# A change to a kernel

A Trainium2 kernel in raw Bass. Each change is traced through the code before it is run; then its result is given, and at the end why.

## The inputs

From the reference program:

~~~python
D_MODEL = 1024
BATCH = 1
SEQ = 512
DEPTH = 2
GRID_W = 64
CTX_LEN = 256
EPS = 1e-6
F32 = jnp.float32
A_HEADS = 4
A_HEAD_DIM = 64
A_WIDTH = A_HEADS * A_HEAD_DIM
A_CHUNK = 128
B_HEADS = 8
B_NOPE = 64
B_ROPE = 32
B_QK = B_NOPE + B_ROPE
B_V = 64
B_WIDTH = B_HEADS * B_V
B_Q_RANK = 256
B_KV_RANK = 128
B_QBLOCK = 128
ROPE_THETA = 10000.0
C_HEADS = 4
C_DK = 64
C_DV = 64
C_KWIDTH = C_HEADS * C_DK
C_WIDTH = C_HEADS * C_DV
C_CHUNK = 64
D_MIX = A_WIDTH + B_WIDTH + C_WIDTH
IN_SPLITS = (A_WIDTH, A_WIDTH, B_Q_RANK, B_KV_RANK, B_ROPE, C_KWIDTH, C_KWIDTH, C_KWIDTH, C_WIDTH, C_WIDTH)
D_IN = sum(IN_SPLITS)
SPLIT_IDX = tuple(sum(IN_SPLITS[:i + 1]) for i in range(len(IN_SPLITS) - 1))
P_HEADS = 8
P_KEY_DIM = 256
P_N_KEYS = 128
P_N_EXPERTS = P_N_KEYS * P_N_KEYS
P_TOPK = 16
P_TOKEN_BLOCK = 128
kernel_name = 'hybrid_dit_gmlp_mla_hgrn2_peer'
_drawn_inputs = setup_inputs
def setup_inputs(seed: int = 0) -> dict:
    key = jax.random.key(seed)
    ks = jax.random.split(key, 26)
    def nrm(k, shape, scale=1.0):
        return jax.random.normal(k, shape, dtype=F32) * scale
    def gain(k, shape):
        return 1.0 + 0.02 * jax.random.normal(k, shape, dtype=F32)
    return {
        'x': nrm(ks[0], (BATCH, SEQ, D_MODEL)),
        'c': nrm(ks[1], (BATCH, D_MODEL)),
        'ctx': nrm(ks[2], (BATCH, CTX_LEN, D_MODEL)),
        'c_ctx': nrm(ks[3], (D_MODEL,)),
        'ln1_w': gain(ks[4], (DEPTH, D_MODEL)),
        'ln2_w': gain(ks[5], (DEPTH, D_MODEL)),
        'w_mod': nrm(ks[6], (DEPTH, D_MODEL, 6 * D_MODEL), 0.5 * D_MODEL ** -0.5),
        'b_mod': nrm(ks[7], (DEPTH, 6 * D_MODEL), 0.02),
        'w_in': nrm(ks[8], (DEPTH, D_MODEL, D_IN), D_MODEL ** -0.5),
        'w_out': nrm(ks[9], (DEPTH, D_MIX, D_MODEL), D_MIX ** -0.5),
        'a_norm_w': gain(ks[10], (DEPTH, A_WIDTH)),
        'a_w_s': nrm(ks[11], (DEPTH, A_HEADS, A_CHUNK, A_CHUNK), A_CHUNK ** -0.5),
        'a_b_s': gain(ks[12], (DEPTH, A_HEADS, A_CHUNK)),
        'b_q_norm_w': gain(ks[13], (DEPTH, B_Q_RANK)),
        'b_w_uq': nrm(ks[14], (DEPTH, B_Q_RANK, B_HEADS * B_QK), B_Q_RANK ** -0.5),
        'b_kv_norm_w': gain(ks[15], (DEPTH, B_KV_RANK)),
        'b_w_ukv': nrm(ks[16], (DEPTH, B_KV_RANK, B_HEADS * (B_NOPE + B_V)), B_KV_RANK ** -0.5),
        'b_q_head_norm_w': gain(ks[17], (DEPTH, B_QK)),
        'b_k_head_norm_w': gain(ks[18], (DEPTH, B_QK)),
        'c_lb_logits': nrm(ks[19], (DEPTH, 2, C_KWIDTH)),
        'c_out_norm_w': gain(ks[20], (DEPTH, C_DV)),
        'p_w_q': nrm(ks[21], (DEPTH, D_MODEL, P_HEADS * P_KEY_DIM), D_MODEL ** -0.5),
        'p_sub_keys': nrm(ks[22], (DEPTH, P_HEADS, 2, P_N_KEYS, P_KEY_DIM // 2), (P_KEY_DIM // 2) ** -0.5),
        'p_u': nrm(ks[23], (DEPTH, P_N_EXPERTS, D_MODEL), D_MODEL ** -0.5),
        'p_v': nrm(ks[24], (DEPTH, P_N_EXPERTS, D_MODEL), 1.0),
    }
def setup_inputs(seed=0):
    import zlib
    import numpy as np
    out = dict(_drawn_inputs(seed))
    spreads = {}
    factors = {'a_norm_w': 2.968,
     'a_b_s': 3.076,
     'b_q_norm_w': 7.634,
     'b_kv_norm_w': 4.848,
     'b_q_head_norm_w': 7.867,
     'b_k_head_norm_w': 6.51,
     'c_out_norm_w': 3.658}
    for name, (base, spread) in spreads.items():
        noise = np.random.default_rng([zlib.crc32(name.encode()), seed]).standard_normal(out[name].shape)
        drawn = base * np.exp(spread * noise) if base else spread * noise
        out[name] = __import__('jax').numpy.asarray(drawn.astype(out[name].dtype))
    for name, factor in factors.items():
        out[name] = (out[name] * factor).astype(out[name].dtype)
    return out
~~~

## The kernel

This version passes the check below. Parts that the changes do not touch are left out, as marked.

~~~python
from collections import defaultdict
from contextlib import ExitStack
import numpy as np
import concourse.bass as bass
from concourse import mybir
P = 128
DEPTH = 2
D = 1024
KD = D // P
NCTX, NLAT = 256, 512
T = NCTX + NLAT
NTT = T // P
# ... lines 13 to 40 left out
LAYER_TILES = IN_TILES + OUT_TILES + WQ_TILES + EXPERT_TILES
# ... lines 42 to 71 left out
def route_order(layer):
    whole = [s // P for s, n in GATHERED[layer] if n == P]
    return whole + list(range(DENSE[layer][0] // P, NTT))
# ... lines 75 to 95 left out
def build_program(nc, mod_pairs, mod_tiles, tiles, x_in, consts, params, bmod, cond, cond_rows, arow, aws, bw, keys, lblog, rope, expert_pairs, rows0, rows1, gates, out):
# ... lines 97 to 124 left out
    psum_A_full = semaphore("psum_A_full")
# ... lines 126 to 144 left out
    av_squared = semaphore("av_squared")
    a_sums = semaphore("a_sums")
# ... lines 147 to 190 left out
    x_added = semaphore("x_added")
    keys_landed = semaphore("keys_landed")
    q_ready = semaphore("q_ready")
    cand_raw = semaphore("cand_raw")
    cand_exp = semaphore("cand_exp")
    sel_ready = semaphore("sel_ready")
    sel_copied = semaphore("sel_copied")
    ab_ready = semaphore("ab_ready")
    ab_spread = semaphore("ab_spread")
    lookup_ready = semaphore("lookup_ready")
    picks_full = semaphore("picks_full")
    keys_turned = semaphore("keys_turned")
    oh_ready = semaphore("oh_ready")
    oh_first = semaphore("oh_first")
    oh_last = semaphore("oh_last")
    oh_distance = semaphore("oh_distance")
    oh_passed = semaphore("oh_passed")
    gates_full = semaphore("gates_full")
    gelu_ready = semaphore("gelu_ready")
    w_ready = semaphore("w_ready")
    out_stored = semaphore("out_stored")
    at = [((nc.sbuf_base + 31) // 32) * 32]
    def place(name, shape, dt=F32, offset=None):
        size = int(np.prod(shape[1:])) * 4
        if offset is None:
            offset = at[0]
            at[0] += (size + 31) // 32 * 32
        return nc.alloc_sbuf_tensor_at(name, shape, dt, offset=offset)
    xT = place("xT", [P, KD, T])
    raw = place("raw", [P, RAW, D])
    SH = at[0]
    split_hi = place("split_hi", [P, SPLIT, KD, P], F32R)
    split_lo = place("split_lo", [P, SPLIT, KD, P], F32R)
    HB = at[0]
    h_hi = place("h_hi", [P, KD, T], F32R)
    h_lo = place("h_lo", [P, KD, T], F32R)
    CW = consts.shape[1]
    cst = place("cst", [P, CW])
    mod = place("mod", [P, DEPTH * MOD_TILES, 2])
    modA = place("modA", [P, DEPTH, 2, KD, 2])
    par = place("par", [P, DEPTH, NPAR])
    bm = place("bm", [P, DEPTH * MOD_TILES])
    lb = place("lb", [P, 8, 4])
    c_raw = place("c_raw", [P, KD, 2])
    small = place("small", [P, 160])
    first_key = place("first_key", [P, 4, 2])
    ident2 = place("ident2", [P, HALF])
    ident_b = nc.alloc_sbuf_tensor_at("ident_b", [P, P], BF16, offset=at[0])
    slots_b = nc.alloc_sbuf_tensor_at("slots_b", [P, TOPK], BF16, offset=at[0] + 2 * P)
    at[0] += 2 * P + 2 * TOPK
    RB = at[0]
    assert RB + 75520 <= nc.sbuf_usable_end, (RB + 75520, nc.sbuf_usable_end)
    def in_r(name, offset, shape, dt=F32):
        assert offset + int(np.prod(shape[1:])) * 4 <= nc.sbuf_usable_end - RB, name
        return place(name, shape, dt, RB + offset)
    o = [0]
    def const(w):
        o[0] += w
        return cst[:, o[0] - w:o[0]]
    ident, ones, bones, iota = const(P), const(P), const(P), const(P)
    iota16 = const(TOPK)
    masks = const(SLOTS * 64).rearrange("p (l t) -> p l t", l=SLOTS)
    resets = const(T + 1)
    assert o[0] == CW
    a_wsT = in_r("a_wsT", 71424, [P, 4, P])
    a_bias = in_r("a_bias", 73472, [P, 2, P])
    a_norm = in_r("a_norm", 74496, [P, 256])
    mod_w = [place("mod_w%d" % m, [P, 2, KD, P], F32, SH + 8192 * m) if m < 2 else
             in_r("mod_w%d" % m, 15360 + 8192 * (m - 2), [P, 2, KD, P]) for m in range(MOD_SLOTS)]
    sq = in_r("sq", 0, [P, 2, T])
    root = in_r("root", 6144, [P, T])
    tmp = in_r("tmp", 9216, [P, 2, T])
    av = in_r("av", 6144, [P, NTT, 256])
    bq = in_r("bq", 12288, [P, 2, T])
    bkv = in_r("bkv", 18432, [P, T])
    krx = in_r("krx", 21504, [P, 2, T])
    ci = in_r("ci", 27648, [P, NTT, 256])
    cq = in_r("cq", 33792, [P, 2, T])
    lf = in_r("lf", 39936, [P, 4, T])
    kk = in_r("kk", 52224, [P, 4, T])
    cb_f = in_r("cb_f", 0, [P, 2, T])
    cb_b = in_r("cb_b", 64512, [P, 2, T])
    cb = [cb_f[:, 0], cb_f[:, 1], cb_b[:, 0], cb_b[:, 1]]
    av_sq = in_r("av_sq", 12288, [P, NTT, 256])
    attm = in_r("attm", 70656, [P, 2, 2, SLOTS, 64])
    kk_sum = in_r("kk_sum", 6144, [P, 2, T])
    mixF = place("mixF", [P, KD, T], F32, HB)
    HL = HB + KD * T * 4
    au = place("au", [P, 2, T], F32, HB + 6144)
    cg = place("cg", [P, 2, T], F32, HB + 12288)
    states = place("states", [P, 4, NTT, P], F32, HL)
    khT = place("khT", [P, NTT, 4, P], F32, HL + 12288)
    lvls = (place("lvl0", [P, 2, NLB, P], F32, SH), place("lvl1", [P, 2, NLB, P], F32, SH + 8192),
            place("lvl2", [P, 2, NLB, P], F32, HL + 12288))
    def halves(ap, offset, m, step):
        return bass.AP(ap.tensor, ap.offset + offset, [list(ap.ap[0]), [2 * m, P // (2 * m)], [step, 2], [1, m]])
    o_sq = in_r("o_sq", 24576, [P, T])
    o_rt = in_r("o_rt", 70656, [P, T])
    w_uq = place("w_uq", [P, 2048 + 1024], F32, SH + 18432)
    bc = in_r("bc", 27648, [P, 4, T])
    pt = in_r("pt", 39936, [P, PT_SLOTS, 2, NLAT])
    vt = place("vt", [P, NTT, BH // 2, 3 * BV], F32, SH)
    qn = in_r("qn", 52224, [P, 2, T])
    kn = in_r("kn", 58368, [P, 2, T])
    q_sq = place("q_sq", [P, T], F32, HL + 18432)
    k_sq = place("k_sq", [P, T], F32, HL + 21504)
    q_raw = place("q_raw", [P, T], F32, HL)
    q_rot = place("q_rot", [P, T], F32, HL + 3072)
    k_raw = place("k_raw", [P, T], F32, HL + 6144)
    h_rt = place("h_rt", [P, 2, T], F32, HL + 9216)
    sums = in_r("sums", 64512, [P, 2, T])
    cond_r = place("cond_r", [P, 2, D], F32, SH + 18432)
    mod_prod = place("mod_prod", [P, D], F32, SH + 18432 + 8192)
    cond_late = in_r("cond_late", 0, [P, 2, D])
    prod_late = in_r("prod_late", 8192, [P, D])
    mod_sum = place("mod_sum", [P, MOD_OWN[0], 2], F32, SH + 18432 + 12288)
    mix_r = in_r("mix_r", 12288, [P, 2, T], F32R)
    keysT = in_r("keysT", 67328, [P, WQ_TILES, P])
    q_hp = in_r("q_hp", 8192, [P, 2, T])
    s_work = in_r("s_work", 14336, [P, NTT, P])
    sv = in_r("sv", 17408, [P, NTT, WQ_TILES, TOPK])
    si = in_r("si", 23552, [P, NTT, WQ_TILES, TOPK], U32)
    si_b = in_r("si_b", 29696, [P, NTT, WQ_TILES, TOPK], BF16)
    cand = in_r("cand", 35840, [P, PH, NCAND])
    lookup = in_r("lookup", 44032, [P, 2, P, TOPK], BF16)
    cand2 = in_r("cand2", 0, [P, PH, NCAND])
    code = in_r("code", 38400, [P, 4, PH * TOPK], U32)
    bests = in_r("bests", 52224, [P, 2, PH, TOPK])
    best_i = in_r("best_i", 53760, [P, PH, TOPK], U32)
    ab_i = in_r("ab_i", 54272, [P, 2, PH * TOPK], U32)
    ab_f = in_r("ab_f", 55296, [P, 2, PH * TOPK])
    gate = in_r("gate", 56320, [P, P])
    ident_nk = in_r("ident_nk", 56832, [P, P])
    idxT = in_r("idxT", 58112, [P, 3, T])
    distance = in_r("distance", 56320, [P, P])
    minus_gate = in_r("minus_gate", 49152, [P, T])
    onehot = in_r("onehot", 0, [P, 4, 2, 4, P])
    g_buf = in_r("g_buf", 16384, [P, 2, P, TB])
    pick_i = in_r("pick_i", 67328, [P, 2 * PICKS + HALF], U32)
    pick_g = in_r("pick_g", 68608, [P, 2 * PICKS + HALF])
    pick_w = in_r("pick_w", 69888, [P, 2 * PICKS + HALF])
    spare_i = in_r("spare_i", 70912, [P, HALF], U32)
    spare_g = in_r("spare_g", 71168, [P, HALF])
    h_wide = place("h_wide", [P, 2 * KD, T], F32, HB)
    y_tok = place("y_tok", [P, KD, T], F32, HL)
    y_last = in_r("y_last", 71424, [P, KD, P])
    def h_token(j):
        return h_wide[:, :, NCTX:NCTX + HALF] if j == 2 else h_wide[:, 0:KD, j * P:(j + 1) * P]
    def as_h(ap, j):
        return ap.rearrange("p (k t) -> p k t", t=HALF if j == 2 else P)
    def y_token(j):
        return y_last[:] if j == 2 else y_tok[:, :, j * P:(j + 1) * P]
    W_hi, W_lo, gel, g_in, rows = [], [], [], [], []
    for l in range(DEPTH):
        n, at_r = DENSE[l][1], 0
        for bufs, name, shape, dt in ((W_hi, "W_hi", [P, 2, n], F32R), (W_lo, "W_lo", [P, 2, n], F32R),
                                      (gel, "gel", [P, 2, n], F32), (g_in, "g_in", [P, 2, n // TB, 4 * TB], F32),
                                      (rows, "rows", [P, RINGS[l], 2 * D], F32)):
            bufs.append(in_r("%s%d" % (name, l), at_r, shape, dt))
            at_r += int(np.prod(shape[1:])) * 4
        assert at_r <= 67328
    psV = nc.alloc_psum_tensor("psV", [P, 4, 512], F32)
    psA = nc.alloc_psum_tensor("psA", [P, 4, 512], F32)
    def resident(q):
        return psV[:, q] if q < 4 else psA[:, q - 3]
    def y_bank(j, c):
        return psV[:, 0] if j == 2 else psA[:, 2 * j + c]
    IN0 = [l * LAYER_TILES for l in range(DEPTH)]
    OUT0 = [n + IN_TILES for n in IN0]
# ... lines 360 to 363 left out
    chunk_f = list(range(NTT))
    chunk_b = [1, 0] + list(range(NTT - 1, 1, -1))
# ... lines 366 to 381 left out
    def _(pe):
# ... lines 383 to 530 left out
        def hgrn(l):
            own = segs_of(l, False)
            for n in range(IN0[l], OUT0[l]):
                seen.n[raw_landed[n % RAW]] += 16
            pe.wait_ge(khat_ready, seen.upto(khat_ready))
            for tt in range(NTT):
# ... lines 537 to 543 left out
            for i in range(NTT - 1):
# ... lines 545 to 618 left out
        def attention(l):
# ... lines 620 to 668 left out
            def values(h, s, n, j, halves_):
                slot, pairs = seen.n[pt_used] % PT_SLOTS, (NTT if s else NCTX // P) // 2
# ... lines 671 to 684 left out
            for tt in range(NTT):
# ... lines 686 to 1009 left out
    def _(pool):
# ... lines 1011 to 1023 left out
        for l in range(DEPTH):
# ... lines 1025 to 1047 left out
            pool.wait_ge(sel_copied, seen.upto(sel_copied, NTT - DENSE[l][0] // P))
# ... lines 1049 to 1094 left out
                pool.wait_ge(w_ready, seen.upto(w_ready, 2))
                if s % 2 and s // 2 + 2 < NQUAD:
                    load_gates(s // 2 + 2)
            pool.wait_ge(x_ready, 3 + 2 * l)
            if l + 1 < DEPTH:
                a_weights(l + 1)
        pool.dma_start(out, xT[:, :, NCTX:T]).then_inc(out_stored, 16)
        pool.wait_ge(out_stored, 16)
    @block.scalar
    def _(act):
        seen = Counts()
        seen.n[psum_A_free] = 4
        A = nc.scalar.activation
        splits = [0]
        def split_to(end):
            while splits[0] < end:
                n = splits[0]
                splits[0] += 1
                if n % LAYER_TILES < PLAIN_TILES or n % 2 == 0:
                    act.wait_ge(raw_landed[n % RAW], seen.upto(raw_landed[n % RAW], 16))
                if n >= SPLIT:
                    act.wait_ge(tile_passed, seen.at(tile_passed, n - SPLIT + 1))
                A(split_hi[:, n % SPLIT].rearrange("p k n -> p (k n)"), raw[:, n % RAW, :], ACT.Copy).then_inc(hi_done, 1)
                act.wait_ge(hi_done, seen.upto(hi_done))
        def pair(f):
            return psA[:, f:f + 2, :].rearrange("p b n -> p (b n)")
        def square(k, t0):
            if k >= 2:
                act.wait_ge(sq_used, seen.upto(sq_used))
            A(sq[:, k % 2, t0:T], xT[:, k, t0:T], ACT.Square).then_inc(sq_ready, 1)
            act.wait_ge(sq_ready, seen.upto(sq_ready))
        def norm(l, which):
            segs = segs_of(l, which == 0)
            t0 = segs[-1][0]
            if which == 0:
                for k in range(KD):
                    square(k, t0)
            A(small[:, 152:153], EPS_COL, ACT.Ln)
            if which:
                act.wait_ge(x_ready, seen.upto(x_ready))
            f = seen.bank(psum_A_full)
            act.wait_ge(psum_A_full, seen.upto(psum_A_full, 2))
            for b, (s, n, _) in enumerate(segs):
                ins = A(root[:, s:s + n], psA[:, f + b, 0:n], ACT.Ln, bias=EPS_COL, scale=1.0 / D)
            ins.then_inc(psum_A_free, 2)
            act.wait_ge(psum_A_free, seen.upto(psum_A_free, 2))
            A(root[:, t0:T], root[:, t0:T], ACT.Exp, scale=-0.5).then_inc(root_ready, 1)
            act.wait_ge(root_ready, seen.upto(root_ready))
            for k in range(KD):
                act.wait_ge(tmp_ready, seen.upto(tmp_ready))
                for s, n, j in segs:
                    shift = mod[:, l * 48 + which * 24 + k, j:j + 1]
                    ins = A(h_hi[:, k, s:s + n], tmp[:, k % 2, s:s + n], ACT.Identity, bias=shift)
                ins.then_inc(hhi_ready, 1)
                act.wait_ge(hhi_ready, seen.upto(hhi_ready))
                if l == 0 and which == 0 and k in (1, 2):
                    split_to(k)
        def copy_pair(f, segs, fn, dst, rows=slice(0, P), src_rows=None, **kw):
            src_rows = src_rows or rows
            for b, (s, n, _) in enumerate(segs):
                ins = A(dst[rows, s:s + n], psA[src_rows, f + b, 0:n], fn, **kw)
            return ins
        def token_values(dst, segs):
            for s, n, _ in segs:
                f = seen.bank(psum_A_full)
                act.wait_ge(psum_A_full, seen.upto(psum_A_full, 2))
                A(dst[:, s // P:(s + n) // P, :].rearrange("p t c -> p (t c)"), pair(f)[:, 0:2 * n], ACT.Copy).then_inc(psum_A_free, 2)
                act.wait_ge(psum_A_free, seen.upto(psum_A_free, 2))
        def in_projection(l):
            own = segs_of(l, False)
            both = segs_of(l, True)
            for p in range(IN_TILES):
                split_to(min(IN0[l] + p + 4, OUT0[l]))
                if p in (4, 8):
                    token_values(av if p == 4 else ci, own if p == 4 else both)
                    if p == 8:
                        latent_root(0, own, 256)
                    if p == 4:
                        t0 = own[-1][0] // P
                        A(av_sq[:, t0:], av[:, t0:], ACT.Square).then_inc(av_squared, 1)
# ... lines 1175 to 1180 stand in the diff
                    continue
                f = seen.bank(psum_A_full)
                act.wait_ge(psum_A_full, seen.upto(psum_A_full, 2))
                if p < 4:
                    copy_pair(f, both, ACT.Sigmoid, lf[:, p])
                    ins = copy_pair(f, both, ACT.Sigmoid, kk[:, p], scale=-1.0)
                elif p < 8:
                    ins = copy_pair(f, own, ACT.Copy, bq[:, p - 6])
                elif p == 13:
                    act.wait_ge(bn_ready, seen.upto(bn_ready))
                    copy_pair(f, both, ACT.Copy, krx[:, 0], slice(64, 96))
                    ins = copy_pair(f, both, ACT.Copy, krx[:, 1], slice(64, 96), slice(96, 128))
                elif p == 10:
                    ins = copy_pair(f, both, ACT.Copy, bkv[:])
                else:
                    ins = copy_pair(f, own, ACT.Copy, cq[:, p - 11], scale=0.125)
                ins.then_inc(psum_A_free, 2)
                act.wait_ge(psum_A_free, seen.upto(psum_A_free, 2))
                if p == 7:
                    t0 = own[-1][0]
                    A(krx[:, :, t0:T], bq[:, :, t0:T], ACT.Square).then_inc(bsq_ready, 1)
                    act.wait_ge(bsq_ready, seen.upto(bsq_ready))
                elif p == 10:
                    A(krx[:, 1], bkv[:], ACT.Square).then_inc(bsq_ready, 1)
                    act.wait_ge(bsq_ready, seen.upto(bsq_ready))
                elif p == 11:
                    latent_root(1, both, 128)
                if p == 3:
                    act.sem_inc(gate_raw, 1)
                    act.wait_ge(f_ready, seen.upto(f_ready))
                    A(lf[:], lf[:], ACT.Ln).then_inc(logf_ready, 1)
                    act.wait_ge(logf_ready, seen.upto(logf_ready))
            banks = []
            for t in range(2):
                banks.append(seen.bank(psum_A_full))
                act.wait_ge(psum_A_full, seen.upto(psum_A_full, 2))
            for t in range(2):
                copy_pair(banks[t], own, ACT.Copy, au[:, t]).then_inc(psum_A_free, 2)
                act.wait_ge(psum_A_free, seen.upto(psum_A_free, 2))
            for t in range(2):
                f, full = held[l][2 * t:2 * t + 2]
                act.wait_ge(psum_V_full, full)
                for b, (s, n, _) in enumerate(own):
                    ins = A(cg[:, t, s:s + n], psV[:, f + b, 0:n], ACT.Silu)
                ins.then_inc(psum_V_free, 2)
                act.wait_ge(psum_V_free, full + 4)
            act.sem_inc(proj_ready, 1)
        def latent_root(j, segs, width):
            t0 = segs[-1][0]
            f = seen.bank(psum_A_full)
            act.wait_ge(psum_A_full, seen.upto(psum_A_full, 2))
            for b, (s, n, _) in enumerate(segs):
                ins = A(krx[:, j, s:s + n], psA[:, f + b, 0:n], ACT.Ln, bias=EPS_COL, scale=1.0 / width)
            ins.then_inc(psum_A_free, 2)
            act.wait_ge(psum_A_free, seen.upto(psum_A_free, 2))
            A(krx[:, j, t0:T], krx[:, j, t0:T], ACT.Exp, scale=-0.5).then_inc(b_root, 1)
            act.wait_ge(b_root, seen.upto(b_root))
        def value_root():
            act.wait_ge(a_sums, seen.upto(a_sums))
            A(small[:, 24:48], small[:, 0:24], ACT.Ln, bias=EPS_COL, scale=1.0 / 64).then_inc(act_chain, 1)
            act.wait_ge(act_chain, seen.upto(act_chain))
            A(small[:, 24:48], small[:, 24:48], ACT.Exp, scale=-0.5).then_inc(a_root, 1)
            act.wait_ge(a_root, seen.upto(a_root))
        def e_powers():
            act.wait_ge(e_raw, seen.upto(e_raw))
            A(lf[:], lf[:], ACT.Exp, scale=-1.0).then_inc(e_exp, 1)
            act.wait_ge(e_exp, seen.upto(e_exp))
        def hgrn(l):
            for tt in range(NTT):
                f = seen.bank(psum_A_full)
                act.wait_ge(psum_A_full, seen.upto(psum_A_full, 2))
                A(khT[:, tt].rearrange("p d n -> p (d n)"), psA[:, f, :], ACT.Copy).then_inc(psum_A_free, 2)
                act.wait_ge(psum_A_free, seen.upto(psum_A_free, 2))
            act.sem_inc(khT_ready, 1)
            for d, part in enumerate((cb_f, cb_b)):
                ins = A(lf[:, 2 * d:2 * d + 2], part[:], ACT.Exp)
            ins.then_inc(gx_exp, 1)
            act.wait_ge(gx_exp, seen.upto(gx_exp))
            def decays(u):
                lvl = lvls[u % 3]
# ... lines 1261 to 1273 left out
        def attention(l):
# ... lines 1275 to 1361 left out
            for tt in range(NTT):
# ... lines 1363 to 1399 left out
            split_to(OUT0[l] + 1)
            mix_high(MIX_ORDER[4:6])
            take_out(BH - 1)
            split_to(OUT0[l] + 2)
# ... lines 1404 to 1409 left out
        def route(l):
            segs = segs_of(l, False)
            for t in range(WQ_TILES):
                split_to(min(WQ0[l] + t + 3, EX0[l]))
# ... lines 1414 to 1445 left out
            split_to(EX0[l] + 2)
# ... lines 1447 to 1483 left out
        def experts(l):
# ... lines 1485 to 1511 left out
            split_to(EX0[l] + 4)
            for c in range(2):
                gelu(c, 0)
                split_to(EX0[l] + 5 + c)
                high(c, 0)
            spread = ((1, 1, 1, 1, 1), (0, 1, 1, 0, 1))[l]
            for s in range(NSUPER):
                base = EX0[l] + 4 * s + 6
                for c in range(2):
# ... lines 1521 to 1523 left out
                    split_to(min(base + c + 1, end))
                    weigh(spread[1] if c == 0 else 0)
                for c in range(2):
                    split_to(min(base + c + 3, end))
# ... lines 1528 to 1531 left out
            split_to(min(EX0[l] + EXPERT_TILES + 2, N_TILES))
        for b in range(2):
            act.sem_inc(g_stored[b], 16)
            seen.n[g_stored[b]] = 16
        EPS_COL, EPS96_COL = small[:, 150:151], small[:, 151:152]
        act.wait_ge(small_landed, 16 * 5)
        A(c_raw[:], c_raw[:], ACT.Silu).then_inc(cond_ready, 1)
        act.wait_ge(cond_ready, seen.upto(cond_ready))
        act.wait_ge(cond_landed, 16)
        A(cond_r[:], cond_r[:], ACT.Silu).then_inc(cond_rows_ready, 1)
        act.wait_ge(cond_rows_ready, 1)
        act.wait_ge(mod_ready, seen.upto(mod_ready))
        A(lb[:, 3:5, :], lb[:, 3:5, :], ACT.Exp).then_inc(lb_exp, 1)
        act.wait_ge(lb_exp, seen.upto(lb_exp))
        T0 = [0]
        for l in range(DEPTH):
            T0[0] = segs_of(l, False)[-1][0]
            act.wait_ge(x_ready, seen.upto(x_ready))
            act.wait_ge(x_landed, 16 * KD)
            norm(l, 0)
            in_projection(l)
            hgrn(l)
            attention(l)
            for t in range(OUT_TILES):
                split_to(OUT0[l] + t + 3)
                act.wait_ge(x_added, seen.upto(x_added))
                square(t, T0[0])
            norm(l, 1)
            route(l)
            build_gates(l)
            experts(l)
    @block.vector
    def _(dve):
        seen = Counts()
        seen.n[psum_V_free] = 4
        V = nc.vector
        splits = [0]
        def split_one():
            n = splits[0]
            splits[0] += 1
            if n % LAYER_TILES < PLAIN_TILES or n % 2 == 0:
                dve.wait_ge(raw_landed[n % RAW], seen.upto(raw_landed[n % RAW], 16))
            if n >= SPLIT:
                dve.wait_ge(tile_passed, seen.at(tile_passed, n - SPLIT + 1))
            dve.wait_ge(hi_done, seen.upto(hi_done))
            V.tensor_tensor(split_lo[:, n % SPLIT].rearrange("p k n -> p (k n)"), raw[:, n % RAW, :],
                            split_hi[:, n % SPLIT].rearrange("p k n -> p (k n)").bitcast(F32), ALU.subtract).then_inc(lo_done, 1)
            dve.wait_ge(lo_done, seen.upto(lo_done))
        def split_to(end):
            while splits[0] < end:
                split_one()
        def norm(l, which):
            segs = segs_of(l, which == 0)
            t0 = segs[-1][0]
            dve.wait_ge(root_ready, seen.upto(root_ready))
            def lo(k):
                dve.wait_ge(hhi_ready, seen.upto(hhi_ready))
                for s, n, j in segs:
                    shift = mod[:, l * 48 + which * 24 + k, j:j + 1]
                    ins = V.scalar_tensor_tensor(h_lo[:, k, s:s + n], tmp[:, k % 2, s:s + n], shift,
                                                 h_hi[:, k, s:s + n].bitcast(F32), ALU.add, ALU.subtract)
                ins.then_inc(h_ready, 1)
                dve.wait_ge(h_ready, seen.upto(h_ready))
            for k in range(KD):
                if l == 0 and which == 0 and k in (3, 5):
                    split_to(k // 2)
                for s, n, j in segs:
                    ins = V.scalar_tensor_tensor(tmp[:, k % 2, s:s + n], xT[:, k, s:s + n],
                                                 modA[:, l, which, k, j:j + 1], root[:, s:s + n], ALU.mult, ALU.mult)
                ins.then_inc(tmp_ready, 1)
                dve.wait_ge(tmp_ready, seen.upto(tmp_ready))
                if k:
                    lo(k - 1)
            lo(KD - 1)
        def log_forget(l):
            dve.wait_ge(gate_raw, seen.upto(gate_raw))
            if l == DEPTH - 1:
                for dt in range(4):
                    V.tensor_scalar(lf[:, dt], lf[:, dt], lb[:, 6, dt:dt + 1], lb[:, 5, dt:dt + 1], ALU.mult, ALU.add)
                    ins = V.tensor_scalar(kk[:, dt], kk[:, dt], lb[:, 6, dt:dt + 1], None, ALU.mult)
                ins.then_inc(dve_chain, 1)
# ... lines 1613 to 1621 stand in the diff
                    ins = V.tensor_tensor_scan(cb[dt][:, ::-1], resets[:, 1:T + 1][:, ::-1], lf[:, dt, ::-1], 0.0,
                                               ALU.mult, ALU.add)
            ins.then_inc(dve_chain, 1)
            dve.wait_ge(dve_chain, seen.upto(dve_chain))
            for dt in range(4):
                b4 = cb[dt].rearrange("p (c t) -> p c t", t=P)
                end = b4[:, :, P - 1:P] if dt < 2 else b4[:, :, 0:1]
                ins = V.tensor_tensor(lf[:, dt].rearrange("p (c t) -> p c t", t=P), b4,
                                      end.broadcast_to([P, NTT, P]), ALU.subtract)
            ins.then_inc(e_raw, 1)
            dve.wait_ge(e_raw, seen.upto(e_raw))
        def value_squares(l):
            t0 = segs_of(l, False)[-1][0] // P
            dve.wait_ge(av_squared, seen.upto(av_squared))
            V.tensor_reduce(small[:, 4 * t0:24], av_sq[:, t0:].rearrange("p t (h c) -> p (t h) c", c=64), AX.X, ALU.add).then_inc(a_sums, 1)
            dve.wait_ge(a_sums, seen.upto(a_sums))
        def value_norm(l):
            t0 = segs_of(l, False)[-1][0] // P
            dve.wait_ge(a_root, seen.upto(a_root))
            v4 = av[:, t0:].rearrange("p t (h c) -> p (t h) c", c=64)
            V.tensor_tensor(v4, v4, small[:, 24 + 4 * t0:48].unsqueeze(2).broadcast_to([P, 24 - 4 * t0, 64]), ALU.mult).then_inc(dve_chain, 1)
            dve.wait_ge(dve_chain, seen.upto(dve_chain))
            dve.wait_ge(aw_landed, seen.upto(aw_landed, 48))
            V.tensor_tensor(av[:, t0:], av[:, t0:], a_norm[:].unsqueeze(1).broadcast_to([P, NTT - t0, 256]), ALU.mult).then_inc(vn_ready, 1)
            dve.wait_ge(vn_ready, seen.upto(vn_ready))
        def latent_norm(l, keys):
            t0 = segs_of(l, False)[-1][0]
            dve.wait_ge(b_root, seen.upto(b_root))
            def weight(name, i=0):
                return par[:, l, PAR[name] + i:PAR[name] + i + 1]
            if keys:
                V.scalar_tensor_tensor(bkv[:], bkv[:], weight("bkvn"), krx[:, 1], ALU.mult, ALU.mult).then_inc(bn_ready, 1)
                dve.wait_ge(bn_ready, seen.upto(bn_ready))
            else:
                for k in range(2):
                    V.scalar_tensor_tensor(bq[:, k, t0:T], bq[:, k, t0:T], weight("bqn", k), krx[:, 0, t0:T], ALU.mult, ALU.mult)
        def decayed_keys():
            dve.wait_ge(e_exp, seen.upto(e_exp))
            V.tensor_tensor(lf[:], lf[:], kk[:], ALU.mult).then_inc(khat_ready, 1)
            dve.wait_ge(khat_ready, seen.upto(khat_ready))
        def in_projection(l):
            for p in range(IN_TILES):
                split_to(min(IN0[l] + p + 4, OUT0[l]))
# ... lines 1665 to 1671 stand in the diff
                    value_norm(l)
                elif p == 7:
                    decayed_keys()
                elif p in (9, 12):
                    latent_norm(l, p == 12)
            for sem in (psum_V_full, psum_V_free):
                seen.n[sem] += 4
        def gated_mlp(l):
            segs = segs_of(l, False)
            for hp in range(2):
                f = seen.bank(psum_V_full)
                dve.wait_ge(psum_V_full, seen.upto(psum_V_full, 2))
                for b, (s, n, _) in enumerate(segs):
                    ins = V.tensor_tensor(mixF[:, hp, s:s + n].rearrange("p (t c) -> p t c", c=P),
                                          psV[:, f + b, 0:n].rearrange("p (t c) -> p t c", c=P),
                                          a_bias[:, hp].unsqueeze(1).broadcast_to([P, n // P, P]), ALU.add)
                ins.then_inc(psum_V_free, 2)
                dve.wait_ge(psum_V_free, seen.upto(psum_V_free, 2))
            t0 = segs[-1][0]
            V.tensor_tensor(mixF[:, 0:2, t0:T], mixF[:, 0:2, t0:T], au[:, :, t0:T], ALU.mult)
        def hgrn(l):
            own = segs_of(l, False)
            units = recurrence_units(l)
            def log_decays(u):
                hp, _, tt, _ = units[u]
                lvl = lvls[u % 3]
                if u >= 3:
                    dve.wait_ge(unit_passed, seen.upto(unit_passed))
                b = cb[hp][:, tt * P:(tt + 1) * P]
                for li, m in enumerate(LEVELS):
                    ref = b.rearrange("p (b t) -> p b t", t=2 * m)[:, :, m - 1:m]
                    ins = V.tensor_tensor(halves(lvl[:, 0, li], 0, m, NLB * P + m), halves(b, 0, m, m),
                                          ref.unsqueeze(2).broadcast_to([P, P // (2 * m), 2, m]), ALU.subtract)
                ins.then_inc(lvl_raw, 1)
                dve.wait_ge(lvl_raw, seen.upto(lvl_raw))
            dve.wait_ge(proj_ready, seen.upto(proj_ready))
            log_decays(0)
            log_decays(1)
            gated_mlp(l)
            V.tensor_tensor(kk_sum[:], kk[:, 0:2], kk[:, 2:4], ALU.add).then_inc(dve_chain, 1)
            dve.wait_ge(dve_chain, seen.upto(dve_chain))
            dve.wait_ge(khT_ready, seen.upto(khT_ready))
            dve.wait_ge(gx_exp, seen.upto(gx_exp))
            for d in range(2):
                col = P - 1 if d == 0 else 0
                ins = V.tensor_copy(small[:, 52 + 12 * d:64 + 12 * d].rearrange("p (a c) -> p a c", a=2),
                                    lf[:, 2 * d:2 * d + 2, col::P])
            ins.then_inc(dve_chain, 1)
            dve.wait_ge(dve_chain, seen.upto(dve_chain))
            t0 = own[-1][0]
            for d in range(2):
                ins = V.tensor_tensor(lf[:, 2 * d:2 * d + 2, t0:T], lf[:, 2 * d:2 * d + 2, t0:T], cq[:, :, t0:T], ALU.mult)
            ins.then_inc(qexp_ready, 1)
            dve.wait_ge(qexp_ready, seen.upto(qexp_ready))
            dve.wait_ge(states_zero, seen.upto(states_zero))
            for i in range(NTT - 1):
                f = seen.bank(psum_V_full)
                dve.wait_ge(psum_V_full, seen.upto(psum_V_full, 2))
                for d in range(2):
                    order = chunk_f if d == 0 else chunk_b
                    c, nxt = order[i], order[i + 1]
                    for t in range(2):
                        dt = 2 * d + t
                        for r in (slice(0, 64), slice(64, 128)):
                            ins = V.scalar_tensor_tensor(
                                states[r, dt, nxt, r], states[r, dt, c, r], small[r, 52 + 6 * dt + c:53 + 6 * dt + c],
                                psV[r, f, dt * P + r.start:dt * P + r.stop], ALU.mult, ALU.add)
                ins.then_inc(psum_V_free, 2)
                dve.wait_ge(psum_V_free, seen.upto(psum_V_free, 2))
            dve.sem_inc(state_ready, 1)
            def decayed(u):
                hp, _, tt, _ = units[u]
                lvl = lvls[u % 3]
                c0 = tt * P
                dve.wait_ge(lvl_exp, seen.upto(lvl_exp))
                for li, m in enumerate(LEVELS):
                    k3 = halves(lvl[:, 0, li], 0, m, m)
                    V.tensor_tensor(k3, k3, halves(kk[:, hp, c0:c0 + P], 0, m, 2 * T + m), ALU.mult)
                V.tensor_tensor(lvl[:, 1], lvl[:, 1], cq[:, hp, c0:c0 + P].unsqueeze(1).broadcast_to([P, NLB, P]),
                                ALU.mult).then_inc(qk_ready, 1)
# ... lines 1752 to 1788 left out
        def attention(l):
# ... lines 1790 to 1893 left out
            split_to(OUT0[l] + 1)
            mix_split(l, MIX_ORDER[6:KD - 1])
            split_to(OUT0[l] + 2)
# ... lines 1897 to 1916 left out
        def route(l):
            segs = segs_of(l, False)
            tts = [(b, tt, tt - s // P) for b, (s, n, _) in enumerate(segs) for tt in range(s // P, (s + n) // P)]
            for t in range(WQ_TILES):
                split_to(min(WQ0[l] + t + 3, EX0[l]))
# ... lines 1922 to 2058 left out
            split_to(EX0[l] + 2)
# ... lines 2060 to 2076 left out
        def experts(l):
# ... lines 2078 to 2122 left out
            split_to(EX0[l] + 4)
            for c in range(2):
                product(c, 0)
                split_to(EX0[l] + 5 + c)
                low(c, 0)
            spread = ((2, 2, 2, 2, 2), (1, 1, 1, 1, 2))[l]
            for s in range(NSUPER):
# ... lines 2130 to 2133 left out
                split_to(min(base + 1, end))
# ... lines 2135 to 2137 left out
                split_to(min(base + 2, end))
# ... lines 2139 to 2142 left out
                for c in range(2):
                    split_to(min(base + c + 3, end))
# ... lines 2145 to 2148 left out
            split_to(min(EX0[l] + EXPERT_TILES + 2, N_TILES))
# ... lines 2150 to 2216 left out
        for l in range(DEPTH):
# ... lines 2218 to 2223 left out
            for t in range(OUT_TILES):
                split_to(OUT0[l] + t + 3)
# ... lines 2226 to 2262 left out
    return np.ascontiguousarray(np.concatenate(parts, axis=1).astype(f32)), rope.reshape(BR, 4, T).astype(f32)
# ... lines 2264 to 2350 left out
~~~

## The check

Each version is built for the chip and then run in the instruction-level simulator with its race detector on. The run must end, and the outputs must be finite and agree with the reference within bounds. A version can fail by a data race, a semaphore race, a deadlock, NaN or inf, wrong values, a read of memory that it has not written, or a refusal by the build. The simulator fills memory that was never written with NaN and refuses most reads of bytes that still belong to an earlier tile. The race detector takes semaphore waits and drains, with what follows from them, as order. Queue order serves between TensorE's matmuls and transposes, except in the row-tile case below; on another engine it does not order a compute instruction's write after an earlier compute instruction's read, whatever the distance. It also counts as data races, when nothing orders them, two engines on one PSUM bank and 32-partition quadrant, reads included; two matmuls from different row tiles of one tiling mode into one bank and quadrant; and two Pool instructions in which different Q7 cores both read or both write the same 16 partitions, the cores being counted from each operand's start partition. A wait on an engine's compute instruction covers its earlier compute instructions. Most reads of SBUF or PSUM bytes last written under another tensor's name are refused, padding included.

## Change 1, to the kernel above

~~~diff
--- before.py
+++ after.py
@@ -1175,6 +1175,8 @@
                         act.wait_ge(av_squared, seen.upto(av_squared))
                     continue
                 if p == 5:
+                    split_to(IN0[l] + 10)
+                if p == 7:
                     value_root()
                     e_powers()
                 if p in (5, 9) or p >= HELD_AT:
@@ -1613,9 +1615,11 @@
                 dve.wait_ge(dve_chain, seen.upto(dve_chain))
             V.tensor_scalar(lf[:], lf[:], 2.0 ** -64, None, ALU.max).then_inc(f_ready, 1)
             dve.wait_ge(f_ready, seen.upto(f_ready))
-        def decay_sums():
+        def decay_sums(l):
             dve.wait_ge(logf_ready, seen.upto(logf_ready))
             for dt in range(4):
+                if dt == 2:
+                    split_to(IN0[l] + 10)
                 if dt < 2:
                     ins = V.tensor_tensor_scan(cb[dt], resets[:, 0:T], lf[:, dt], 0.0, ALU.mult, ALU.add)
                 else:
@@ -1665,7 +1669,7 @@
                 if p == 3:
                     log_forget(l)
                 elif p == 4:
-                    decay_sums()
+                    decay_sums(l)
                 elif p == 5:
                     value_squares(l)
                 elif p == 6:
~~~

### Trace

1. The diff, hunk by hunk.
 - ACT `in_projection`, p == 5: `value_root()` and `e_powers()` go; `split_to(IN0[l] + 10)` arrives. It touches split_hi, raw, hi_done and tile_passed.
 - ACT, p == 7: `value_root()` (a_sums, act_chain, a_root, small 0:48) and `e_powers()` (e_raw, e_exp, lf) now stand here, before that trip's PSUM wait.
 - DVE `decay_sums(l)`: gains an argument and, at dt == 2, `split_to(IN0[l] + 10)` (split_lo, lo_done).
 - DVE call at p == 4 passes `l`.

2. ACT splits, layer 0. At p = 4 `split_to` reaches 8. At p = 5 it reaches 9, then the new line reaches 10; at p = 6 the target 10 is a no-op, and at p = 7 it is 11. The value of SPLIT is left out. vt, w_uq and mod_sum, laid over SH up to and past 30720 bytes, suit SPLIT = 4 (32768 bytes in the two rings). Tile 9 then waits for tile_passed 6, meaning tiles 0 to 5. `token_values` at p = 4 fills av with 256 columns, which is tiles 4 and 5, so PE reaches that count from splits already made. Nothing printed makes this wait depend on the later splits.

3. DVE splits. Before decay_sums, p = 4 reaches 8. At dt == 2 the DVE does tiles 8 and 9, each behind `dve.wait_ge(hi_done, ...)`, values 9 and 10. Can ACT reach these without the DVE? ACT needs f_ready at p = 3 (DVE p = 3, already given), its own Ln, then psum_A_full for tiles 4 and 5, whose low halves the DVE finished by p = 3. It then waits on its own av_squared and splits 8 and 9 at p = 5. No wait on e_raw or a_sums comes before those splits now. No cycle there.

4. Later waits. DVE p = 5 needs av_squared (ACT p = 4). DVE p = 6 `value_norm` needs a_root, now ACT p = 7. Before it ACT needs tile 6 in psum_A_full and, for split 10, tile_passed 7; tile 6's low half exists since DVE p = 3, and raw slots up to tile 9 are consumed by both splitters. a_sums comes from DVE p = 5 and e_raw from p = 4, both before value_norm. DVE p = 7 `decayed_keys` gets e_exp from ACT p = 7. The printed waits close without a deadlock.

5. Splitting between scans. `ins` at the end of decay_sums' scan loop is the dt = 3 scan, issued after the split, so dve_chain covers all four scans. The split operands are the same as elsewhere. This place holds.

6. What else did the moved waits order? `value_root` opens with `act.wait_ge(a_sums, ...)`. a_sums is incremented by
 `V.tensor_reduce(small[:, 4 * t0:24], av_sq[:, t0:]...)`, the DVE's read of av_sq. Placement: `av_sq = in_r("av_sq", 12288, [P, NTT, 256])` is 6 × 256 × 4 = 6144 bytes, RB + 12288 to 18432. `bq = in_r("bq", 12288, [P, 2, T])` is 2 × 768 × 4 = 6144 bytes, the same range. The two names are one piece of SBUF.

7. Who writes bq first? ACT at p == 6: `ins = copy_pair(f, own, ACT.Copy, bq[:, p - 6])`, bq[:, 0], bytes 12288 to 15360 in layer 0 if `own` covers every token. That is av_sq tiles 0 to 2. With t0 at 256 tokens the write starts at 13312 and the read at 14336, so both still meet in 14336 to 15360.

8. Is that write after the reduce? Formerly ACT at p = 5 waited on a_sums, and p = 6 followed. Now ACT between av_squared and the p = 6 copy waits on raw_landed, tile_passed, hi_done and psum_A_full. Those lead to PE and the loaders. PE's tile 6 needs low halves through tile 6, lo_done 7. Even a wait for low tile 9 would be no cover, because the DVE makes it inside decay_sums at p = 4, while the reduce is at p = 5. The DVE's increments after the reduce start with a_sums itself, and its next consumer on ACT is at p = 7. PE's body is left out, but no projection operand of tile 6 comes from a_sums.

9. Timing shows the danger is real. After tile 9's split the DVE still runs two scans, four subtractions and the e_raw wait before the reduce starts, while ACT needs only tile 6 from PE. The Trainium skill describes the engines as independent processors joined only by semaphores, with unsynchronised access to the same memory a hazard. ACT's write of bq[:, 0] and the DVE's read of av_sq are therefore unordered on every schedule.

10. Remaining places. The p = 7 copy to bq[:, 1] follows value_root, so it is covered. lf's Exp still waits e_raw. small 24:48 still reaches value_norm through a_root.

11. Weighing. The splits neither deadlock nor clash. The lost a_sums wait before p = 6 leaves a write after read between ACT and DVE on the aliased bytes, in layer 0 first. Should the copy land first, the reduce would read bytes under another name or bad squares; that depends on timing, while the race does not. The forecast is a data race.

Verdict before the run: it fails with a data race (chance of passing: 4 in 100).

### Result

The version failed with a data race.

~~~text
RaceCondition: Single-core race (core 0)
READ(av_sq_91) without proper synchronization with prior op WRITE(bq_82) which is Activation instruction #62, but this READ is only synchronized with Activation instructions through #61.
Prior Instruction I-12591 : ACT Activation wait:S[psum_A_full]>=16 out=[dt.float32@bq_82_set+256:[[1536, 128], [1, 512]]] in=[dt.float32@psA_set+1024:[[2048, 128], [1, 512]], 0, 1, 0] func=ActivationFunctionType.Copy 
Current Instruction I-20977 : DVE TensorReduce wait:S[av_squared]>=1 out=[dt.float32@small_62_set:[[160, 128], [1, 24]]] in=[dt.float32@av_sq_91_set:[[1536, 128], [64, 24], [1, 64]]] op=AluOpType.add axis=AxisListType.X  update:S[a_sums]++1
~~~

## Trying a fix

Steps 6 to 8 found this. I-12591 is the ACT `p == 6` copy into bq, offset 256, 512 columns; I-20977 is the `value_squares` reduce of av_sq. The repair puts a_sums before that copy, so `value_root()` alone returns to `p == 6`; `e_powers()` stays.

~~~diff
--- before.py
+++ after.py
@@ -1177,6 +1177,7 @@
                 if p == 5:
                     split_to(IN0[l] + 10)
+                if p == 6:
+                    value_root()
                 if p == 7:
-                    value_root()
                     e_powers()
                 if p in (5, 9) or p >= HELD_AT:
~~~

`value_root()` waits for a_sums before ACT's first bq copy, so the reduce has finished reading av_sq. Tiles 8 and 9 are still split first on both engines. The new risk is a deadlock: a_sums needs av_squared and hi_done up to tile 9, both given by ACT at `p == 4` and `p == 5`, so no cycle appears. The bytes written by this copy belong to no operand of the scans, and lf still waits for e_raw. A fault behind left-out PE or loader lines remains possible, chiefly in layer 1. Chance of passing: 88 in 100.

The patched version passed the check.

The pass confirms that `value_root()` at p == 6 supplies the missing order and that no deadlock follows in the simulator; the patched version was not run on a chip. The patch cures the fault. `value_root()` stood at p == 5 before change 1, so the patch does not return it to p == 6 but gives up one of the two trips by which the change delayed it. The early splits and the later `e_powers()` stay. Taking the a_sums wait out of `value_root()` and placing it before that copy, with the two activations left at p == 7, would be another way; it was not run.

## Why change 1 failed

The check's text decides it: between two engines only waits and drains, with what follows from them, count as order. Before the change, the a_sums wait at p == 5 put the reduce before the bq copy; at p == 7 it comes after that copy.

A chip would be exposed too: the Trainium skill's "Trainium Architecture — The Big Picture" calls unsynchronised access to the same memory a real hazard, and an early copy could put bq values into the sums of squares.

The trace in hindsight. Steps 6 to 8 decided it and hold: the shared 12288 base, the copy at p == 6, and the lost a_sums wait. The message's 24 groups of 64 settle the "if" in step 7: layer 0 reads all six tiles, so the case with t0 at 256 tokens was not needed there.

Steps 2 and 4 rested on an inferred SPLIT, and steps 2, 3, 4 and 8 on the left-out PE body. The deadlock that steps 2 to 4 ruled out does not appear in the patched version, which keeps both early splits. The trace named no second fault, and the run of the patched version showed none.

To carry over. When a wait moves later in one engine's stream, list every read and write between its old and new place, and compare their byte ranges, from the `in_r` and `place` offsets, with what the awaited engine reads or writes before its increment. Where two ranges meet and at least one side writes, something else must still order the two; in one PSUM bank and quadrant, two reads by different engines count as well.
